# A change to a kernel

A Trainium2 kernel in raw Bass. Each change is traced through the code before it is run; then its result is given, and at the end why.

## The inputs

From the reference program:

~~~python
D_MODEL = 1024
BATCH = 1
SEQ = 256
DEPTH = 1
HEAD_DIM = 64
SWA_HEADS = 8
SWA_KV_HEADS = 2
SWA_GROUP = SWA_HEADS // SWA_KV_HEADS
WINDOW = 128
DIFF_HEADS = 4
DIFF_VDIM = 2 * HEAD_DIM
BLOCK = 128
D_FF = 2816
CONV_WIDTH = 3
RMS_EPS = 1e-6
NEG_INF = -1e30
SWA_Q = SWA_HEADS * HEAD_DIM
SWA_KV = SWA_KV_HEADS * HEAD_DIM
DIFF_QK = DIFF_HEADS * 2 * HEAD_DIM
DIFF_V = DIFF_HEADS * DIFF_VDIM
IN_COLS = SWA_Q + 2 * SWA_KV + 2 * DIFF_QK + DIFF_V + 2 * D_MODEL
MEM_LEN = 256
CONV_CH = 512
CONV_GROUPS = 8
MOBA_HEADS = 8
MOBA_HEAD_DIM = 64
MOBA_WIDTH = MOBA_HEADS * MOBA_HEAD_DIM
MOBA_BLOCK = 256
MOBA_TOPK = 3
MOBA_QCHUNK = 16
MEM_HEADS = 4
MEM_HEAD_DIM = 128
MEM_WIDTH = MEM_HEADS * MEM_HEAD_DIM
N_BRANCH = 3
IN_SPLITS = [CONV_CH, CONV_CH, CONV_CH, MOBA_WIDTH, MOBA_WIDTH, MOBA_WIDTH, MEM_WIDTH,
             D_MODEL, D_MODEL, D_MODEL]
IN_COLS_2 = sum(IN_SPLITS)
FFN_CONV_WIDTH = 3
EPS = 1e-6
_drawn_inputs = setup_inputs
def setup_inputs(seed=0):
    out = dict(first_inputs(seed))
    for name, value in second_inputs(seed + 1).items():
        if name != "x":
            out[name + "_2"] = value
    return out
def setup_inputs(seed=0):
    import zlib
    import numpy as np
    out = dict(_drawn_inputs(seed))
    spreads = {}
    factors = {'norm1_g': 8.0,
     'swa_sinks': 10.855,
     'diff_lambda': 2.778,
     'diff_subln_g': 8.0,
     'norm2_g': 6.901,
     'conv_b': 8.0,
     'g_mix_2': 3.044,
     'b_gate_2': 8.0,
     'conv_b_2': 24.376,
     'moba_q_gain_2': 32.643,
     'moba_k_gain_2': 31.266,
     'g_mem_2': 8.0,
     'memq_gain_2': 8.0,
     'memk_gain_2': 8.0,
     'g_ffn_2': 15.069,
     'ffn_conv_b_2': 21.249}
    for name, (base, spread) in spreads.items():
        noise = np.random.default_rng([zlib.crc32(name.encode()), seed]).standard_normal(out[name].shape)
        drawn = base * np.exp(spread * noise) if base else spread * noise
        out[name] = __import__('jax').numpy.asarray(drawn.astype(out[name].dtype))
    for name, factor in factors.items():
        out[name] = (out[name] * factor).astype(out[name].dtype)
    return out
~~~

## The kernel

This version passes the check below. Parts that the changes do not touch are left out, as marked.

~~~python
from contextlib import ExitStack
import numpy as np
import concourse.bass as bass
from concourse import mybir
ALU = mybir.AluOpType
ACT = mybir.ActivationFunctionType
F32 = mybir.dt.float32
F32R = mybir.dt.float32r
I32 = mybir.dt.int32
AX_X = mybir.AxisListType.X
P = 128
D = 1024
KT = D // P
S = 256
NT = S // P
# ... lines 16 to 21 left out
EPS = 1e-6
# ... lines 23 to 37 left out
        for _ in range(n):
# ... lines 39 to 42 left out
    after = {WIN1 + at: (a,) for a, at in enumerate((6, 8, 11, 14, 15, 16, 17, 18, 19, 20), 10)}
# ... lines 44 to 50 left out
MEMKV, WIN1, BR1, WO1, FFN1 = 0, 4, 21, 25, 29
# ... lines 52 to 66 left out
IN2 = [(k, c0 + 256 * i) for k, c0, n in (("q", 1536, 2), ("k", 2048, 2), ("v", 2560, 2), ("qm", 3072, 2),
                                           ("cc", 512, 2), ("cx", 1024, 2), ("cb", 0, 2), ("g", 3584, 12))
       for i in range(n)]
ITEMS1 = {4: ("swa", 0), 5: ("swa", 1), 6: ("swa", 2), 7: ("swa", 3),
          8: ("diff", 0), 9: ("diff", 1), 10: ("diff", 2), 11: ("diff", 3)}
ITEMS2 = {11: ("moba", 0), 13: ("moba", 1), 15: ("moba", 2), 17: ("moba", 3), 19: ("mem", 0), 21: ("mem", 1)}
ITEM_NO = {("swa", i): i for i in range(4)}
ITEM_NO.update({("diff", i): 4 + i for i in range(4)})
ITEM_NO.update({("moba", i): 8 + i for i in range(4)})
ITEM_NO.update({("mem", i): 12 + i for i in range(2)})
Y_TILE = {"swa": 0, "moba": 4}
SCORE_BANK, PT_BANKS, PV_BANK = 4, (3, 6), 7
TURN_BANK = 4
START_STEPS = ([(0, kt) for kt in range(3)] + [(1, kt) for kt in range(3)] + [(0, 3), (1, 3)]
# ... lines 81 to 92 stand in the diff
WIDE_BANKS = {("a", 0): (0, 6), ("g", 0): (1, 5), ("a", 1): (7, 4), ("g", 1): (2, 3)}
BCAST = 256
def landings(r):
    return r // RAW + (1 if r % RAW else 0)
def unit_banks(w):
# ... lines 98 to 104 left out
    if w >= WIN1 + FIRST and w < WIN2:
        return ((w - WIN1 - 1) % 3,)
    return (w % 3 if w >= WIN2 else w - WIN1 if w >= WIN1 else (w - WIN1) % 3,)
def build_evacuations():
    counts, done, last_in, before = {"act": 0, "dve": 0, "x1": 0, "x5": 0}, {}, {}, {}
# ... lines 110 to 117 left out
        before[w] = {last_in[b] for b in unit_banks(w) if b in last_in}
# ... lines 119 to 121 left out
EVACUATED, BANK_BEFORE = build_evacuations()
def item_spans(kind):
    return {"mem": [(1, 257), (257, 513)], "swa": [(0, 129), (129, 386)]}.get(kind, [(1, 129), (129, 385)])
# ... lines 125 to 127 left out
def two_blocks(nc, t, out):
    ctx = ExitStack()
    with ctx:
        base = [(nc.sbuf_base + 63) // 64 * 64]
        def place(name, shape, dt, at=None):
            n = int(np.prod(shape[1:])) * 4
            where = base[0] if at is None else at
            if at is None:
                base[0] += (n + 63) // 64 * 64
            return nc.alloc_sbuf_tensor_at(name, shape, dt, offset=where), where
# ... lines 138 to 144 stand in the diff
        vtok, _ = place("vtok", [P, NT, 640], F32)
        kmem, _ = place("kmem", [P, 4, S], F32)
        vmem, _ = place("vmem", [P, NT, 512], F32)
        yhi, y_at = place("yhi", [P, 12, S], F32R)
# ... lines 149 to 152 left out
        dist_i, _ = place("dist_i", [P, 384], I32, at=pt_at)
        lam_in, _ = place("lam_in", [P, 4, HD], F32, at=pt_at + 2048)
        dist_swa, _ = place("dist_swa", [P, 384], F32)
        dist_diff, _ = place("dist_diff", [P, 384], F32)
        causal, _ = place("causal", [P, 384], F32)
        vec, _ = place("vec", [P, NV], F32)
        ident, _ = place("ident", [P, P], F32)
        mean_d, _ = place("mean_d", [P, P], F32)
        mean_128, _ = place("mean_128", [P, P], F32)
        mean_64, _ = place("mean_64", [P, P], F32)
        small, _ = place("small", [P, 256], F32)
        std, _ = place("std", [P, N_STAT], F32)
# ... lines 165 to 171 stand in the diff
        spread_r, _ = place("spread_r", [P, S], F32)
        wide_hi, _ = place("wide_hi", [P, KT, WIDE], F32R, at=y_at + 8 * S * 4)
        wide_lo, _ = place("wide_lo", [P, KT, WIDE], F32R, at=y_at + 8 * S * 4 + KT * WIDE * 4)
        xt, _ = place("xt", [P, NT, D], F32, at=scratch_at)
        xn, _ = place("xn", [P, NT, D], F32, at=scratch_at + 8 * S * 4)
        gate, _ = place("gate", [P, 24, S], F32, at=scratch_at)
        tmp, _ = place("tmp", [P, KT, S], F32, at=scratch_at + 16 * S * 4)
        conv_c, _ = place("conv_c", [P, 4, S], F32, at=scratch_at + 12 * S * 4)
        conv_t, _ = place("conv_t", [P, 4, S], F32, at=scratch_at + 8 * S * 4)
        conv_u, _ = place("conv_u", [P, 4, S + 2], F32, at=scratch_at + 19 * S * 4)
        sq_lo, _ = place("sq_lo", [P, KT, S], F32, at=scratch_at)
        sq_mid, _ = place("sq_mid", [P, KT, S], F32, at=scratch_at + 8 * S * 4)
        fa, _ = place("fa", [P, 2, 2, S + 2], F32, at=scratch_at)
        fc, _ = place("fc", [P, 2, 2 * S], F32, at=scratch_at + 5 * 1024)
        fg, _ = place("fg", [P, 2, 2 * S], F32, at=scratch_at + 9 * 1024)
        fp, _ = place("fp", [P, 2, 2 * S], F32, at=scratch_at + 13 * 1024)
        cw, _ = place("cw", [P, 2, 4, 2], F32)
        fhi, _ = place("fhi", [P, 2, 2 * S], F32R, at=y_at)
        flo, _ = place("flo", [P, 2, 2 * S], F32R, at=y_at + 4096)
        ps = ctx.enter_context(nc.psum_tensor("ps", [P, 8, 512], F32))
# ... lines 192 to 194 left out
        mem, mhi, mlo = proj, yhi, ylo
        QA, KA, QD, KD = 0, (4, 13), 5, 9
        Q2, K2, QM = 0, 4, 8
# ... lines 198 to 204 stand in the diff
        sinks = small[:, 104:112]
        nmax, rsum, rinv = small[:, 112:116], small[:, 116:120], small[:, 120:124]
        neglam = small[:, 124:125]
        lam_d, lam_e, lam_s = small[:, 126:128], small[:, 128:130], small[:, 130:131]
        gdiff, gmoba, gmem = small[:, 131:132], small[:, 132:133], small[:, 133:134]
        eps = small[:, 134:135]
        eps_root = small[:, 140:141]
        rlam = small[:, 136:138]
# ... lines 213 to 216 left out
        def sem(name):
            if name not in sems:
                sems[name] = ctx.enter_context(nc.semaphore(name))
            return sems[name]
# ... lines 221 to 224 left out
        emptied = {"act": sem("emptied_by_act"), "dve": sem("emptied_by_dve"),
                   "x1": sem("x1_ready"), "x5": sem("x5_ready")}
        def unit_source(w):
            for name, first in (("w_o_2", WO2), ("branches_2", BR2), ("w_in_2", WIN2), ("w_out", WO1),
                                ("branches", BR1), ("w_in", WIN1), ("w_mem_kv_2", MEMKV)):
# ... lines 230 to 239 left out
        def _(sp):
            def load(r, src, it=0):
                if r == 0:
                    return
                if r >= RAW:
                    sp.wait_ge(raw_done, it * BODY + (r - RAW + 1))
                dst = raw[:, r % RAW:r % RAW + 1, :] if len(src.shape) == 3 else raw[:, r % RAW, :]
                sp.dma_start(dst, src).then_inc(landed[r % RAW], 16)
            sp.dma_start(vec[:, :], t["vectors"]).then_inc(sem("vec_landed"), 16)
            for q in range(4):
                sp.dma_start(mem[:, 2 * q:2 * q + 2, :].rearrange("p a b -> p (a b)"), t["mem_2"][:, 2 * S * q:2 * S * q + 2 * S])\
                    .then_inc(sem(f"first_landed{q}"), 16)
                sp.dma_start(raw[:, 0, 512 * q:512 * q + 512], unit_source(MEMKV)[:, 512 * q:512 * q + 512])\
                    .then_inc(sem(f"first_landed{q}"), 16)
            for r, (kind, n) in enumerate(PLAN):
                if r == 1:
                    sp.wait_ge(sem("first_landed1"), 32)
                if r == 2:
                    sp.wait_ge(sem("first_landed3"), 32)
                    sp.dma_start(xt[:, :, :], t["x_rows"].rearrange("(a p) b -> p a b", p=P)).then_inc(sem("xt_landed"), 16)
                    sp.wait_ge(landed[1], 16)
# ... lines 261 to 271 stand in the diff
                    load(r, t["w_ada"][n])
                elif not 0 <= c < 3 * FJ:
                    load(r, unit_source(n))
# ... lines 275 to 278 left out
                elif c == len(FFN_HEAD):
                    with sp.Fori(0, FFN_LOOPS) as it:
# ... lines 281 to 284 left out
            for u in range(4):
                sp.wait_ge(sem("x6_ready"), u + 1)
                sp.dma_start(out[u], x[:, 2 * u:2 * u + 2, :].rearrange("p a b -> p (a b)")).then_inc(sem("stored"), 16)
            sp.wait_ge(sem("stored"), 16 * 4)
# ... lines 289 to 331 left out
        def _(act):
# ... lines 333 to 336 left out
            def copy(dst, src, func=ACT.Copy, **kw):
                return nc.scalar.activation(dst, src, func, **kw)
# ... lines 339 to 354 left out
            def square(src, dst, i, ready=None):
                if ready is not None:
                    act.wait_ge(ready, i + 1)
                copy(dst[:, 2 * i:2 * i + 2, :], src[:, 2 * i:2 * i + 2, :], ACT.Square).then_inc(sem("sq_ready"), 1)
            def square_all(src, dst, ready=None):
                for i in range(4):
                    square(src, dst, i, ready)
            def root(name, preload=False, tokens=None):
# ... lines 363 to 369 stand in the diff
                if tokens is None:
                    copy(std[:, c:c + n], ps[:, bank, at:at + n], ACT.Sqrt, bias=eps).then_inc(sem(f"{name}_std"), 1)
                    return
                def of(columns, tt):
                    return columns.rearrange("p (c t h) -> p t c h", t=NT, h=heads)[:, tt]
                for tt in range(NT):
                    copy(of(std[:, c:c + n], tt), of(ps[:, bank, 0:n], tt), ACT.Sqrt, bias=tokens[:, tt:tt + 1])\
                        .then_inc(sem(f"{name}_std"), 1)
            def scaled_tile(name, c, gain):
# ... lines 379 to 381 left out
                copy(dst, x[:, c, :], ACT.Identity, scale=gain(c)).then_inc(sem("ghi_ready"), 1)
            def round_h(k, shift=None, src=tmp):
                for c in range(KT):
                    act.wait_ge(sem("scaled_ready"), KT * (k - 1) + c + 1)
                    if shift is None:
                        ins = copy(hhi[:, c, :], src[:, c, :])
                    else:
                        ins = copy(hhi[:, c, :], src[:, c, :], ACT.Identity, bias=shift[:, c:c + 1])
                    ins.then_inc(sem("hhi_ready"), 1)
            def empty(w, dst, src, func=ACT.Copy, **kw):
                act.wait_ge(gemm_done, w + 1)
                copy(dst, src, func, **kw).then_inc(emptied["act"], 1)
            def pair(bank):
                return bank.rearrange("p (a b) -> p a b", a=2)
            def first_tile(i):
# ... lines 397 to 399 left out
                src = ps[:, TURN_BANK + i // 2, S * (i % 2):S * (i % 2) + S]
# ... lines 401 to 403 left out
            def memory_tile(i):
                copy(mhi[:, i, :], mem[:, i, :], ACT.Identity, scale=col("g_mem_2", i)).then_inc(sem("mhi_ready"), 1)
# ... lines 406 to 410 left out
            def first_mean(tt):
                copy(xn[:, tt, :], xt[:, tt, :], ACT.Square, scale=D ** -0.5, accum_out=mean_sq[:, tt:tt + 1])\
                    .then_inc(sem("mean_sq"), 1)
            act.wait_ge(sem("const_made"), MADE_EPS)
            copy(small[:, 164:165], eps, ACT.Sigmoid)
# ... lines 416 to 425 left out
            round_unit(MEMKV + 1)
# ... lines 427 to 429 left out
            copy(eps_root, eps, ACT.Sqrt)
            act.wait_ge(sem("mean_sq"), NT)
            c_one = STAT["one"][0]
            copy(std[:, c_one:c_one + NT], mean_sq, ACT.Sqrt, bias=eps).then_inc(sem("one_std"), 1)
            act.wait_ge(sem("one_rstd"), 1)
            for tt in range(NT):
# ... lines 436 to 453 stand in the diff
            first_tile(7)
            def exps(item):
                kind, i = item
                n = ITEM_NO[item]
                act.wait_ge(sem("max_ready"), n + 1)
                for m in range(2):
                    for q, (a, b) in enumerate(item_spans(kind)):
                        src = ps[:, SCORE_BANK + m, a - 1:b - 1] if kind == "mem" else probs[:, m, a:b]
                        c = 2 * m + q
                        k = STAT["qm"][0] + 4 * i + c
                        ins = copy(probs[:, m, a:b], src, ACT.Exp, bias=nmax[:, c:c + 1], accum_out=rsum[:, c:c + 1],
                                   scale=rstd[:, k:k + 1] if kind == "mem" else 1.0)
                ins.then_inc(sem("exp_done"), 1)
            def empty_pt(item):
                act.wait_ge(sem("pt_done"), ITEM_NO[item] + 1)
                w = 512 if item[0] == "mem" else 384
                copy(pt[:, 0, 0:w], ps[:, PT_BANKS[0], 0:w]).then_inc(sem("pt0_ready"), 1)
                if item[0] in ("moba", "mem"):
                    copy(pt[:, 1, 0:w], ps[:, PT_BANKS[1], 0:w]).then_inc(sem("pt1_ready"), 1)
            def empty_pv(item):
                kind, i = item
                act.wait_ge(sem("pv_done"), ITEM_NO[item] + 1)
                if kind == "diff":
                    copy(proj[:, KD + i, :], ps[:, PV_BANK, 0:S], ACT.Square)
                    ins = copy(proj[:, QD + i, :], ps[:, PV_BANK, 0:S])
                elif kind == "mem":
# ... lines 480 to 491 left out
            for s in range(18):
# ... lines 493 to 498 left out
                if s >= 1:
                    w, k = WIN1 + s - 1, s - 1
                    kind, bank = IN1[k], ps[:, unit_banks(w)[0], :]
                    if kind == "qa":
                        empty(w, proj[:, QA + 2 * k:QA + 2 * k + 2, :], pair(bank), scale=HD ** -0.5)
# ... lines 504 to 509 left out
                    elif kind == "qd":
                        c = QD + 2 * (k - 3)
                        empty(w, proj[:, c:c + 2, :], pair(bank), scale=HD ** -0.5)
# ... lines 513 to 518 left out
                    else:
                        empty(w, gate[:, 2 * (k - 9):2 * (k - 9) + 2, :], pair(bank), ACT.Tanh, scale=0.5)
                if s == 1:
                    round_half(WIN1 + FIRST, 1)
                elif s not in ITEMS1 and s:
                    round_unit(WIN1 + s + AHEAD)
                if s == 4:
# ... lines 526 to 540 stand in the diff
                    for tt in range(NT):
                        c = STAT["mem"][0] + tt
                        act.wait_ge(emptied["act"], EVACUATED[MEMKV + 3][1])
                        copy(vmem[:, tt, :], vmem[:, tt, :], scale=rstd[:, c:c + 1]).then_inc(sem("vmem_scaled"), 1)
# ... lines 545 to 549 left out
            def square_last(src, dst, c, ready):
                act.wait_ge(sem(ready), c - 2)
                copy(dst[:, c, :], src[:, c, :], ACT.Square).then_inc(sem("sq_ready"), 1)
            def merge_and_project(b0, nbr, o0, k, name, gain):
# ... lines 554 to 560 left out
                for u in range(4):
                    round_unit(o0 + u + AHEAD)
                    if u == 2:
                        copy(eps_root, eps, ACT.Sqrt)
# ... lines 565 to 576 left out
            def round_merged(k, half):
                for i in range(2):
                    act.wait_ge(sem("merged"), 4 * k + 2 * half + i + 1)
                    c = 4 * half + 2 * i
                    copy(hhi[:, c:c + 2, :], mg[:, c:c + 2, :], scale=0.5).then_inc(sem("mghi_ready"), 1)
# ... lines 582 to 586 left out
            def ffn(f):
                w0 = FF[f]
                func = (ACT.Gelu, ACT.Silu)[f]
                def pad_a(c, j, b, it=0):
                    if f:
                        return
                    if j < 2 and isinstance(it, int):
                        act.wait_ge(sem("pads_ready"), 1)
                        for i in range(2):
                            act.wait_ge(sem("wide_a_scaled"), 2 * j + i + 1)
                            ins = copy(fa[:, b, i, 2:S + 2], fg[:, b, S * i:S * i + S], ACT.Identity,
                                       bias=shift_out[:, 4 * j + i:4 * j + i + 1])
# ... lines 599 to 616 left out
                def slot(c, kind, j, it=0):
# ... lines 618 to 620 left out
                    if f and c == 1:
                        act.wait_ge(sem("ffn2_spread"), 1)
                        copy(spread_r[:, :], ps[:, NORMS["ffn2"][3], BCAST:BCAST + S]).then_inc(sem("spread_r_ready"), 1)
# ... lines 624 to 642 left out
                            slot(len(FFN_HEAD) + c, kind, j, it)
                for c, (kind, j) in enumerate(FFN_TAIL):
                    slot(3 * FJ - len(FFN_TAIL) + c, kind, j)
            ffn(0)
# ... lines 647 to 654 stand in the diff
                    if kind in ("q", "k"):
                        act.wait_ge(gemm_done, w + 1)
                        copy(tmp[:, 2 * k:2 * k + 2, :], pair(bank), ACT.Square).then_inc(sem("qk_sq"), 1)
                        empty(w, proj[:, 2 * k:2 * k + 2, :], pair(bank))
                    elif kind == "v":
                        act.wait_ge(gemm_done, w + 1)
                        act.wait_ge(sem("mix_rstd"), 1)
                        for tt in range(NT):
                            r = STAT["mix"][0] + tt
                            ins = copy(vtok[:, tt, 256 * (k - 4):256 * (k - 4) + 256], bank[:, S * tt:S * tt + S],
                                       scale=rstd[:, r:r + 1])
                        ins.then_inc(emptied["act"], 1)
                    elif kind == "qm":
                        c = 2 * (k - 6)
                        act.wait_ge(gemm_done, w + 1)
                        copy(conv_t[:, c:c + 2, :], pair(bank), ACT.Square).then_inc(sem("qm_sq"), 1)
# ... lines 671 to 674 left out
                    elif kind == "g":
                        act.wait_ge(gemm_done, w + 1)
                        g = 2 * (k - 14)
                        copy(gate[:, g, :], bank[:, 0:S], ACT.Tanh, scale=0.5, bias=half_bg[:, g:g + 1])
                        empty(w, gate[:, g + 1, :], bank[:, S:2 * S], ACT.Tanh, scale=0.5, bias=half_bg[:, g + 1:g + 2])
                if s == 4:
                    root("final", preload=True)
                    act.wait_ge(sem("mix_scaled"), 1)
                    copy(std[:, STAT["mix"][0]:STAT["mix"][0] + NT], mix_mean, ACT.Sqrt, bias=eps)\
                        .then_inc(sem("mix_std"), 1)
                if s not in ITEMS2:
                    round_unit(WIN2 + s + AHEAD)
# ... lines 687 to 693 stand in the diff
                        if c % 2:
                            ins.then_inc(sem("sq_ready"), 1)
                if s == 5:
                    root("qk", tokens=eps_mix)
                if s == 6:
                    round_h(2)
                if s == 9:
                    root("qm", tokens=eps_mix)
                if s in (14, 15):
                    i = s - 14
                    act.wait_ge(emptied["dve"], EVACUATED[WIN2 + 12 + i][1])
                    copy(yhi[:, 2 * i:2 * i + 2, :], conv_t[:, 2 * i:2 * i + 2, :]).then_inc(sem("ychi_ready"), 1)
            merge_and_project(BR2, 3, WO2, 1, "x5_ready", gain=lambda c: col("g_ffn_2", c))
            root("ffn2")
            ffn(1)
        @block.vector
        def _(dve):
# ... lines 711 to 767 left out
            def invert(name, halves=1):
                c, n = STAT[name]
                dve.wait_ge(sem(f"{name}_std"), halves)
                V.reciprocal(rstd[:, c:c + n], std[:, c:c + n]).then_inc(sem(f"{name}_rstd"), 1)
            def spread(name, i=0):
                dve.wait_ge(sem(f"{name}_spread"), 1)
                _, heads, _, bank = NORMS[name]
                return pair(ps[:, bank + i, :]) if heads else ps[:, bank, BCAST:BCAST + S]
            def norm_h(k, scaled, shift=None, tmp=tmp):
                for c in range(KT + 2):
                    if c < KT:
                        scaled(c).then_inc(sem("scaled_ready"), 1)
                    if c >= 2:
# ... lines 781 to 787 left out
                        ins.then_inc(sem("hlo_ready"), 1)
# ... lines 789 to 799 left out
            def first_gain(i):
                fold_ada(i)
                dve.wait_ge(raw_done, RAW_OF["ada", i] + 1)
                V.scalar_tensor_tensor(out=gs1[:, i:i + 1], in0=mod[:, 8 + i:9 + i], scalar=1.0, in1=col("norm1_g", i),
                                       op0=ALU.add, op1=ALU.mult).then_inc(sem("first_gain"), 1)
            def first_low(i):
                dve.wait_ge(sem("hhi_ready"), i + 1)
                V.tensor_tensor(hlo[:, i, :], tmp[:, i, :], f32(hhi[:, i, :]), ALU.subtract).then_inc(sem("hlo_ready"), 1)
# ... lines 808 to 831 left out
            for i in range(2):
                V.tensor_tensor_reduce(out=lam_in[:, 2 * i, :], in0=lam_in[:, 2 * i, :], in1=lam_in[:, 2 * i + 1, :],
                                       scale=1.0, scalar=0.0, op0=ALU.mult, op1=ALU.add,
                                       accum_out=lam_d[:, i:i + 1]).then_inc(sem("lam_dots"), 1)
            dve.wait_ge(sem("const_made"), MADE_DIST)
            V.tensor_copy(dist_diff[:, :], dist_i[:, :]).then_inc(sem("dist_float"), 1)
            split_low(MEMKV + 1, fold=False)
            invert("one")
            dve.wait_ge(sem("cs_ready"), 1)
            first_gain(0)
            split_low(MEMKV + 2, fold=False)
            first_gain(1)
            split_low(MEMKV + 3, fold=False)
            first_low(0)
            first_gain(2)
            first_low(1)
            split_low(WIN1, fold=False)
# ... lines 849 to 854 stand in the diff
            first_gain(5)
            first_low(4)
            split_low(WIN1 + 3, fold=False)
            for i in (6, 7):
# ... lines 859 to 864 stand in the diff
                kind, i = item
                n = ITEM_NO[item]
                if kind == "mem":
                    dve.wait_ge(sem("scores_done"), n + 1)
                else:
# ... lines 870 to 880 left out
                    for m in range(2):
                        if kind == "moba":
                            for q, (a, b) in enumerate(item_spans(kind)):
                                c = STAT["qk"][0] + (i * NT + q) * 2 + m
                                ins = V.scalar_tensor_tensor(out=probs[:, m, a:b], in0=ps[:, SCORE_BANK + m, a - 1:b - 1],
                                                             scalar=rstd[:, c:c + 1], in1=causal[:, a - 1:b - 1],
                                                             op0=ALU.mult, op1=ALU.add)
                            continue
                        slope = {"swa": 2.0 ** -(2 * i + m + 1), "diff": 2.0 ** (-2 * (i + 1))}[kind]
                        dist = {"swa": dist_swa, "diff": dist_diff}[kind]
# ... lines 891 to 893 left out
                for q, (a, b) in enumerate(item_spans(kind)):
                    src = ps[:, SCORE_BANK:SCORE_BANK + 2, a - 1:b - 1] if kind == "mem" else probs[:, :, a:b]
# ... lines 896 to 925 left out
            def low_pv(item):
                kind, i = item
                if kind == "diff":
                    return
                dve.wait_ge(sem("yhi_ready"), ITEM_NO[item] + 1)
                if kind == "mem":
# ... lines 932 to 945 left out
            for s in range(18):
                if s not in ITEMS1 and s:
                    split_low(WIN1 + s + AHEAD)
# ... lines 949 to 961 stand in the diff
                        r = spread("diff", i)
                        c = slice(QD + 2 * i, QD + 2 * i + 2)
                        V.scalar_tensor_tensor(out=proj[:, c, :], in0=proj[:, c, :], scalar=gdiff, in1=r,
# ... lines 965 to 971 left out
            def merge(w, b, nbr, k, by_bank=False):
                r, half = b % nbr, b // nbr
                dve.wait_ge(sem("first_bank_done") if by_bank else gemm_done, k + 1 if by_bank else w + 1)
                for i, bank in enumerate(unit_banks(w)):
# ... lines 976 to 979 left out
                    if r == 0:
                        ins = V.scalar_tensor_tensor(out=mg[:, c:c + 2, :], in0=g, scalar=1.0, in1=pair(ps[:, bank, :]),
                                                     op0=ALU.add, op1=ALU.mult)
                        if i == 1:
                            ins.then_inc(emptied["dve"], 1)
                    else:
# ... lines 986 to 988 left out
                        if i == 1:
                            ins.then_inc(emptied["dve"], 1)
                            dve.wait_ge(emptied["dve"], EVACUATED[w][1])
# ... lines 992 to 1057 left out
            def ffn(f):
# ... lines 1059 to 1073 left out
                def convolve(j, b, it=0):
# ... lines 1075 to 1089 left out
                    for tap in range(3):
                        for c in range(2):
                            dst = fc[:, b, S * c:S * c + S]
                            src = fa[:, b, c, tap:tap + S]
                            if tap == 0:
                                V.tensor_scalar(dst, src, cw[:, b, 0, c:c + 1], cw[:, b, 3, c:c + 1],
                                                ALU.mult, ALU.add).then_inc(conv_step, 1)
# ... lines 1097 to 1159 left out
            for c in range(KT):
                if c % 2 == 0:
                    w_down_summed(0, c // 2)
                V.scalar_tensor_tensor(out=x[:, c, :], in0=ps[:, 4 + c // 2, S * (c % 2):S * (c % 2) + S],
                                       scalar=mod[:, 40 + c:41 + c], in1=x[:, c, :], op0=ALU.mult, op1=ALU.add)\
# ... lines 1165 to 1168 left out
            def mix_norm():
                c = STAT["final"][0]
                r = rstd[:, c:c + NT]
                invert("final")
                dve.wait_ge(sem("final_rstd"), 1)
                link(V.tensor_tensor(r_sq, r, r, ALU.mult))
                V.tensor_tensor(mix_mean, r_sq, ps[:, NORMS["mix"][2], SUMMED["mix"]:SUMMED["mix"] + NT], ALU.mult)\
                    .then_inc(sem("mix_scaled"), 1)
                dve.wait_ge(sem("mix_std"), 1)
                m = STAT["mix"][0]
                link(V.tensor_tensor(std_mix, std[:, c:c + NT], std[:, m:m + NT], ALU.mult))
                V.reciprocal(rstd[:, m:m + NT], std_mix).then_inc(sem("mix_rstd"), 1)
                link(V.tensor_tensor(eps_mix, std_mix, std_mix, ALU.mult))
                V.tensor_scalar(eps_mix, eps_mix, EPS, None, ALU.mult).then_inc(sem("eps_mix_made"), 1)
# ... lines 1183 to 1190 stand in the diff
                    for i in range(4):
                        sum_squares("final", SQUARES["final"], sq_mid, i)
# ... lines 1193 to 1204 stand in the diff
                    r = spread("final")
                    for c in range(KT):
                        ins = V.scalar_tensor_tensor(out=x[:, c, :], in0=x[:, c, :], scalar=col("final_g", c), in1=r,
                                                     op0=ALU.mult, op1=ALU.mult)
                    ins.then_inc(sem("x3_ready"), 1)
                if s == 6:
                    for i in range(2):
                        r = spread("qk", i)
# ... lines 1213 to 1215 left out
                    r = spread("mix")
                    norm_h(2, lambda c: V.scalar_tensor_tensor(out=tmp[:, c, :], in0=x[:, c, :], scalar=mix_gain(c), in1=r,
                                                               op0=ALU.mult, op1=ALU.mult))
                    dve.wait_ge(sem("hlo_ready"), 3 * KT)
                    link(V.memset(conv_u[:, :, 0:2], 0.0))
                if s == 9:
                    invert("qm", NT)
# ... lines 1223 to 1227 left out
                if kind == "cx":
                    c = slice(2 * (k - 10), 2 * (k - 10) + 2)
                    dve.wait_ge(emptied["act"], EVACUATED[WIN2 + 8 + (k - 10)][1])
                    V.tensor_tensor(conv_u[:, c, 2:S + 2], conv_c[:, c, :], bank, ALU.mult).then_inc(emptied["dve"], 1)
                if kind == "cb":
                    h = k - 12
                    dve.wait_ge(emptied["dve"], EVACUATED[w - 2][1])
                    for tap in range(3):
                        for i in range(2):
                            c = 2 * h + i
                            src, wt = conv_u[:, c, tap:tap + S], col("conv_w_2", 4 * tap + c)
# ... lines 1239 to 1245 left out
                    V.tensor_tensor(conv_t[:, c, :], conv_t[:, c, :], bank, ALU.mult).then_inc(emptied["dve"], 1)
# ... lines 1247 to 1256 left out
            for u in range(4):
                w = WO2 + u
                dve.wait_ge(gemm_done, w + 1)
                V.tensor_tensor(x[:, 2 * u:2 * u + 2, :], x[:, 2 * u:2 * u + 2, :], pair(ps[:, unit_banks(w)[0], :]),
                                ALU.add).then_inc(sem("x5_ready"), 1)
# ... lines 1262 to 1270 left out
            for u in range(4):
                w_down_summed(1, u)
                V.tensor_tensor(x[:, 2 * u:2 * u + 2, :], x[:, 2 * u:2 * u + 2, :], pair(ps[:, 4 + u, :]),
                                ALU.add).then_inc(sem("x6_ready"), 1)
        @block.tensor
        def _(pe):
            mm = nc.tensor.matmul
# ... lines 1278 to 1283 left out
            def begin(w):
# ... lines 1285 to 1288 left out
                for v in sorted(BANK_BEFORE.get(w, ())):
                    e, n = EVACUATED[v]
                    pe.wait_ge(emptied[e], n)
# ... lines 1292 to 1326 left out
            def both_channels(w, ready, bank=None, h=(hhi, hlo)):
                b = unit_banks(w)[0] if bank is None else bank
                for kt in range(KT):
                    pe.wait_ge(ready[0], ready[1] + (kt // ready[2]) + 1)
                    for i in range(2):
                        for n, (w_, a_) in enumerate(((whi, h[0]), (whi, h[1]), (wlo, h[0]))):
                            ins = mm(ps[:, b, S * i:S * i + S], wt(w_, w, kt, P * i, P, 256), a_[:, kt, :],
# ... lines 1334 to 1336 left out
            def statistics(name, src, ready=None):
                tiles, heads, bank, _ = NORMS[name]
                mean = mean_64[:, 0:P:64] if heads == 2 else (mean_128 if heads else mean_d)[:, 0:1]
                if name in SUMMED:
                    pe.wait_ge(sem(f"{name}_summed"), 1)
                    parts = (0, KT - 1) if name == "two" else (0,)
                    for c in parts:
                        if c:
                            pe.wait_ge(sem("sq_ready"), SQUARES["two"] + 5)
                        for tt in range(NT):
                            at = SUMMED[name] + tt
                            ins = mm(ps[:, bank, at:at + 1], src[:, c, P * tt:P * tt + P], mean,
                                     start=c == 0 and tt == 0, stop=c == parts[-1], skip_group_check=True)
                    ins.then_inc(sem(f"{name}_mean"), 1)
                    return
                for c in range(tiles):
                    if c % 2 == 0:
                        pe.wait_ge(ready[0], ready[1] + c // 2 + 1)
                    for tt in range(NT):
                        if heads:
# ... lines 1357 to 1363 stand in the diff
                tiles, heads, _, bank = NORMS[name]
                at = STAT[name][0]
                pe.wait_ge(sem(f"{name}_rstd"), 1)
                for c in range(first, tiles if heads else 1):
                    for tt in range(NT):
                        b, to = (bank + (c - first) // 2, S * (c % 2)) if heads else (bank, BCAST)
                        rows = P // (heads or 1)
                        for h in range(heads or 1):
                            k = at + (c * NT + tt) * (heads or 1) + h
                            dst = ps[rows * h:rows * h + rows, b, to + P * tt:to + P * tt + P]
                            column = rstd[:, k:k + 1].to_broadcast([P, rows])
                            if heads == 2:
                                ins = mm(dst, column, ident[:, :], start=True, stop=True)
                            else:
                                ins = nc.tensor.transpose(dst, column, ident[:, :])
                ins.then_inc(sem(f"{name}_spread"), 1)
            def first_units():
                begun = set()
                for w, kt in START_STEPS:
                    w += WIN1
# ... lines 1384 to 1389 stand in the diff
                    for i in range(1 if IN1[w - WIN1] == "kava" else 2):
                        ins = three(ps[:, b, S * i:S * i + S], wt(whi, w, kt, P * i, P, 256), wt(wlo, w, kt, P * i, P, 256),
                                    hhi[:, kt, :], hlo[:, kt, :], first and i == 0, last, skip_group_check=True)
                    if IN1[w - WIN1] == "kava":
                        for tt in range(NT):
# ... lines 1395 to 1400 left out
            def memory_values(u):
                w = MEMKV + 2 + u
# ... lines 1403 to 1411 left out
            for kt in range(KT):
# ... lines 1413 to 1417 left out
                for i in range(2):
                    for n, (w_, a_) in enumerate(((whi, mhi), (whi, mlo), (wlo, mhi))):
                        ins = mm(ps[:, unit_banks(MEMKV)[0], S * i:S * i + S], wt(w_, MEMKV, kt, P * i, P, 256), a_[:, kt, :],
                                 start=kt == 0 and i == 0 and n == 0, stop=kt == KT - 1 and n == 2, skip_group_check=True)
            ins.then_inc(gemm_done, 1)
            begin(MEMKV + 1)
            for half in range(2):
                by_rows(MEMKV + 1, half, (mhi, mlo))
            pe.wait_ge(sem("const_made"), MADE_MATRICES)
            for tt in range(NT):
                pe.wait_ge(sem("xn_ready"), tt + 1)
                for c in range(KT):
                    at = S * (c % 2) + P * tt
                    ins = nc.tensor.transpose(ps[:, TURN_BANK + c // 2, at:at + P], xn[:, tt, P * c:P * c + P], ident[:, :])
# ... lines 1432 to 1438 stand in the diff
                if n:
                    pe.wait_ge(sem("exp_done"), n)
                if kind == "diff" and i == 0:
                    pe.wait_ge(emptied["act"], EVACUATED[WIN1 + 6][1])
                if kind == "swa" and i == 0:
                    pe.wait_ge(emptied["act"], EVACUATED[WIN1 + 2][1])
                if kind == "moba" and i == 0:
                    pe.wait_ge(sem("qk_ready"), 2)
                if kind == "mem" and i == 0:
                    pe.wait_ge(emptied["act"], EVACUATED[WIN2 + 7][1])
                    pe.wait_ge(sem("kmem_ready"), 2)
                    pe.wait_ge(sem("vmem_scaled"), NT)
                for m in range(2):
# ... lines 1452 to 1454 left out
                    elif kind == "diff":
# ... lines 1456 to 1458 left out
                    else:
                        q, k = proj[:, QM + 2 * i + m, :], kmem[:, 2 * i + m, :]
                    first = 256 if kind == "mem" else 128
                    b = SCORE_BANK + m
                    mm(ps[:, b, 0:first], q[:, 0:P], k[:, 0:first], start=True, stop=True)
                    ins = mm(ps[:, b, first:first + 256], q[:, P:2 * P], k[:, 0:256], start=True, stop=True)
                ins.then_inc(sem("scores_done"), 1)
            def turn_probs(item):
                kind, i = item
                n = ITEM_NO[item]
# ... lines 1469 to 1474 stand in the diff
                for m in range(1 if kind == "diff" else 2):
                    b = PT_BANKS[m]
                    if kind == "mem":
# ... lines 1478 to 1480 left out
                    for src, dst in blocks:
                        ins = nc.tensor.transpose(ps[:, b, dst:dst + P], probs[:, m, src:src + P], ident[:, :])
                ins.then_inc(sem("pt_done"), 1)
            def values(item):
# ... lines 1485 to 1487 left out
                if kind != "diff":
# ... lines 1489 to 1492 left out
                if kind == "diff" and i == 0:
                    pe.wait_ge(emptied["act"], EVACUATED[WIN1 + 8][1])
                if kind == "moba" and i == 0:
                    pe.wait_ge(emptied["act"], EVACUATED[WIN2 + 5][1])
                for m in range(1 if kind == "diff" else 2):
                    if kind == "swa":
                        o, v = ps[64 * m:64 * m + 64, PV_BANK, 0:S], vtok[:, :, 512 + 64 * (i // 2):576 + 64 * (i // 2)]
                    elif kind == "diff":
# ... lines 1501 to 1523 left out
            for s in range(FIRST, 17):
# ... lines 1525 to 1540 left out
                if s == 13:
                    statistics("diff", proj[:, KD:KD + 4, :], (sem("yhi_ready"), 6))
# ... lines 1543 to 1566 left out
            def ffn(f):
# ... lines 1568 to 1584 left out
                def up(c, kind, j, it=0):
# ... lines 1586 to 1594 left out
                    if f == 0 and c == 5:
                        both_channels(w, (sem("hlo_ready"), KT, 1), bank)
                        return
                    if c == 0:
                        pe.wait_ge(emptied["x5"], EVACUATED[WO2 + 2][1])
# ... lines 1600 to 1639 left out
            for s in range(26):
# ... lines 1641 to 1643 left out
                h = (ghi, glo) if kind in ("q", "k", "v", "qm") else (hhi, hlo)
# ... lines 1645 to 1649 left out
                if s == 0:
                    begin(w)
                    both_channels(w, (sem("glo_ready"), KT, 1), h=h)
                    continue
# ... lines 1654 to 1668 stand in the diff
                    broadcast("mix")
                    broadcast("final")
                if s == 8:
                    pe.wait_ge(sem("x3_ready"), 1)
                    statistics("qm", conv_t, (sem("qm_sq"), 0))
# ... lines 1674 to 1679 left out
def kernel(**inputs):
# ... lines 1681 to 1690 left out
    def row_units(w):
        return w.reshape(FJ, 2, P, D).transpose(0, 2, 1, 3).reshape(FJ, P, UNIT)
    def ada_units(w):
        u = w.T.reshape(6, KT, P, D)
# ... lines 1695 to 1699 left out
    arrays = {
# ... lines 1701 to 1710 left out
        "w_up_2": column_units(a["w_up_2"]),
        "w_down_2": row_units(a["w_down_2"]),
        "vectors": np.concatenate([doubled.get(n, a[n]).reshape(-1, P) for n in _VECTORS]).T,
# ... lines 1714 to 1720 stand in the diff
    nc = bacc.Bacc("TRN2", target_bir_lowering=False, num_devices=1, dynamic_dma_scratch_size=2048)
    feeds, tensors = {}, {}
    for name, v in arrays.items():
# ... lines 1724 to 1728 left out
    return r.results[0]["out"].reshape(4, P, 2, S).transpose(3, 0, 2, 1).reshape(1, S, D)
~~~

## The check

Each version is built for the chip and then run in the instruction-level simulator with its race detector on. The run must end, and the outputs must be finite and agree with the reference within bounds. A version can fail by a data race, a semaphore race, a deadlock, NaN or inf, wrong values, a read of memory that it has not written, or a refusal by the build. The simulator fills memory that was never written with NaN and refuses most reads of bytes that still belong to an earlier tile.

## Change 1, to the kernel above

~~~diff
--- before.py
+++ after.py
@@ -81,12 +81,13 @@
                + [(2, kt) for kt in range(4)] + [(0, 4), (1, 4), (2, 4)] + [(3, kt) for kt in range(5)]
                + [(w, kt) for kt in (5, 6, 7) for w in range(FIRST)])
 NORMS = {"mem": (KT, 0, 3, 3), "one": (KT, 0, 6, 6), "two": (KT, 0, 4, 4), "final": (KT, 0, 3, 6), "mix": (KT, 0, 3, 3),
-         "ffn2": (KT, 0, 3, 3), "memk": (4, 1, 4, 4), "diff": (4, 1, 4, 4), "qk": (8, 2, 4, 4), "qm": (4, 1, 6, None)}
+         "ffn2": (KT, 0, 3, 3), "memk": (4, 1, 3, 6), "diff": (4, 1, 4, 4), "qk": (8, 2, 4, 4), "qm": (4, 1, 6, None)}
 STAT, N_STAT = {}, 0
 for _name, (_tiles, _heads, _, _) in NORMS.items():
     STAT[_name] = (N_STAT, NT * (_tiles * _heads or 1))
     N_STAT += STAT[_name][1]
 SUMMED = {"two": 0, "final": 0, "mix": 2, "ffn2": 0}
+ROWS_AT = {"mem": 16}
 SQUARES = {"two": 0, "final": 5, "mix": 9, "ffn2": 13}
 LAST_TILE_BANK = 3
 WIDE = S + 2
@@ -138,7 +139,8 @@
         raw, _ = place("raw", [P, RAW, UNIT], F32)
         whi, _ = place("whi", [P, SPLIT, UNIT], F32R)
         wlo, _ = place("wlo", [P, SPLIT, UNIT], F32R)
-        x, _ = place("x", [P, KT, S], F32)
+        x, x_at = place("x", [P, KT, S], F32)
+        msq, _ = place("msq", [P, KT, S], F32, at=x_at)
         hhi, _ = place("hhi", [P, KT, S], F32R)
         hlo, _ = place("hlo", [P, KT, S], F32R)
         proj, _ = place("proj", [P, 14, S], F32)
@@ -165,7 +167,6 @@
         rstd, _ = place("rstd", [P, N_STAT], F32)
         _, scratch_at = place("scratch", [P, 24, S], F32)
         cs, _ = place("cs", [P, D], F32)
-        memt, _ = place("memt", [P, NT, D], F32, at=scratch_at + 16 * S * 4)
         memk_sq, _ = place("memk_sq", [P, 4, S], F32, at=probs_at)
         ghi, _ = place("ghi", [P, KT, S], F32R, at=y_at + 8 * S * 4)
         glo, _ = place("glo", [P, KT, S], F32R, at=y_at + 16 * S * 4)
@@ -198,7 +199,7 @@
         mod = small[:, 0:48]
         gs1, gs2 = small[:, 48:56], small[:, 56:64]
         half_bg = small[:, 64:88]
-        mean_sq, mem_sq = small[:, 88:90], small[:, 152:154]
+        mean_sq = small[:, 88:90]
         fgm, eps_mem, eps_mix = small[:, 144:152], small[:, 154:156], small[:, 156:158]
         c_columns, c_sigmoid, shift_out = small[:, 165:173], small[:, 173:181], small[:, 181:189]
         std_mix, r_sq, mix_mean = small[:, 158:160], small[:, 160:162], small[:, 162:164]
@@ -261,11 +262,8 @@
                 if r == 3:
                     sp.wait_ge(sem("xt_landed"), 16)
                 if (kind, n) == ("w", WIN1 + 13):
+                    sp.wait_ge(sem("mem_mean"), 1)
                     sp.dma_start(x[:, :, :].rearrange("p a b -> p (a b)"), t["x"]).then_inc(sem("x_landed"), 16)
-                if (kind, n) == ("w", WIN1 + 9):
-                    sp.wait_ge(sem("hlo_ready"), KT)
-                    sp.dma_start(memt[:, :, :], t["mem_rows"].rearrange("(a p) b -> p a b", p=P))\
-                        .then_inc(sem("memt_landed"), 16)
                 f = 1 if n >= FFN2 else 0
                 c = n - FF[f]
                 if kind == "ada":
@@ -363,7 +361,7 @@
                 if preload:
                     copy(eps_root, eps, ACT.Sqrt)
                 (c, n), (_, heads, bank, _) = STAT[name], NORMS[name]
-                at = SUMMED.get(name, 0)
+                at = ROWS_AT[name] if name in ROWS_AT else SUMMED.get(name, 0)
                 act.wait_ge(sem(f"{name}_mean"), 1)
                 if tokens is not None:
                     act.wait_ge(sem("eps_mem_made" if name == "memk" else "eps_mix_made"), 1)
@@ -436,18 +434,23 @@
                 copy(xn[:, tt, :], xt[:, tt, :], scale=rstd[:, c_one + tt:c_one + tt + 1]).then_inc(sem("xn_ready"), 1)
             round_unit(MEMKV + 2)
             memory_keys(0)
+            copy(msq[:, :, :], mem[:, 0:KT, :], ACT.Square).then_inc(sem("mem_squares"), 4)
             round_unit(MEMKV + 3)
             first_tile(0)
             first_tile(1)
             memory_keys(1)
+            act.wait_ge(emptied["act"], EVACUATED[MEMKV + 1][1])
+            copy(memk_sq[:, :, :], kmem[:, :, :], ACT.Square).then_inc(sem("memk_sq"), 2)
             round_unit(WIN1)
             first_tile(2)
             memory_values(0)
             round_unit(WIN1 + 1)
             first_tile(3)
+            root("mem")
             memory_values(1)
             round_unit(WIN1 + 2)
             first_tile(4)
+            root("memk", tokens=eps_mem)
             round_unit(WIN1 + 3)
             first_tile(5)
             first_tile(6)
@@ -526,15 +529,7 @@
                     act.wait_ge(sem("lam_dots"), 2)
                     copy(lam_e, lam_d, ACT.Exp).then_inc(sem("lam_exp"), 1)
                 attention(ITEMS1, s, WIN1 + s + AHEAD)
-                if s == 13:
-                    act.wait_ge(sem("memt_landed"), 16)
-                    for tt in range(NT):
-                        copy(memt[:, tt, :], memt[:, tt, :], ACT.Square, scale=D ** -0.5,
-                             accum_out=mem_sq[:, tt:tt + 1]).then_inc(sem("mem_mean"), 1)
                 if s == 14:
-                    act.wait_ge(sem("mem_mean"), NT)
-                    c = STAT["mem"][0]
-                    copy(std[:, c:c + NT], mem_sq, ACT.Sqrt, bias=eps).then_inc(sem("mem_std"), 1)
                     root("diff")
                 if s == 16:
                     act.wait_ge(sem("mem_rstd"), 1)
@@ -647,8 +642,6 @@
             for c in range(KT):
                 scaled_tile("x2_ready", c, lambda c: fgm[:, c:c + 1])
             for s in range(27):
-                if s == 2:
-                    root("memk", tokens=eps_mem)
                 if s >= 1:
                     w, k = WIN2 + s - 1, s - 1
                     kind, bank = IN2[k][0], ps[:, unit_banks(w)[0], :]
@@ -687,7 +680,6 @@
                 attention(ITEMS2, s, WIN2 + s + AHEAD)
                 if s == 0:
                     square_all(x, sq_mid)
-                    copy(memk_sq[:, :, :], kmem[:, :, :], ACT.Square).then_inc(sem("memk_sq"), 2)
                 if s == 1:
                     for c in range(KT):
                         ins = copy(sq_lo[:, c, :], x[:, c, :], ACT.Square, scale=col("final_g", c))
@@ -849,6 +841,10 @@
             first_gain(3)
             first_low(2)
             split_low(WIN1 + 1, fold=False)
+            c_mem = STAT["mem"][0]
+            invert("mem")
+            V.scalar_tensor_tensor(out=eps_mem, in0=std[:, c_mem:c_mem + NT], scalar=EPS, in1=std[:, c_mem:c_mem + NT],
+                                   op0=ALU.mult, op1=ALU.mult).then_inc(sem("eps_mem_made"), 1)
             first_gain(4)
             first_low(3)
             split_low(WIN1 + 2, fold=False)
@@ -859,6 +855,7 @@
                 first_gain(i)
                 first_low(i - 1)
             first_low(7)
+            invert("memk", NT)
             fold_ada(8)
             fold_ada(9)
             def scores(item):
@@ -949,13 +946,17 @@
                 if s - 2 in ITEMS1:
                     low_pv(ITEMS1[s - 2])
                 attention(ITEMS1, s, WIN1 + s + AHEAD)
+                if s == 2:
+                    for i in range(2):
+                        r = spread("memk", i)
+                        V.scalar_tensor_tensor(out=kmem[:, 2 * i:2 * i + 2, :], in0=kmem[:, 2 * i:2 * i + 2, :],
+                                               scalar=gmem, in1=r,
+                                               op0=ALU.mult, op1=ALU.mult).then_inc(sem("kmem_ready"), 1)
                 if s == 5:
                     dve.wait_ge(sem("lam_exp"), 1)
                     link(V.tensor_tensor(lam_s, lam_e[:, 0:1], lam_e[:, 1:2], ALU.subtract))
                     link(V.tensor_scalar(neglam, lam_s, LAM_INIT, -1.0, ALU.add, ALU.mult))
                 if s == 14:
-                    invert("mem")
-                    V.tensor_scalar(eps_mem, mem_sq, EPS, EPS, ALU.add, ALU.mult).then_inc(sem("eps_mem_made"), 1)
                     invert("diff")
                 if s == 15:
                     for i in range(2):
@@ -1183,8 +1184,6 @@
             for s in range(27):
                 if s == 4:
                     mix_norm()
-                if s == 2:
-                    invert("memk", NT)
                 if s not in ITEMS2:
                     split_low(WIN2 + s + AHEAD)
                 if s == 0:
@@ -1193,12 +1192,6 @@
                 if s == 1:
                     for i in range(4):
                         sum_squares("mix", SQUARES["mix"], sq_lo, i)
-                if s == 3:
-                    for i in range(2):
-                        r = spread("memk", i)
-                        V.scalar_tensor_tensor(out=kmem[:, 2 * i:2 * i + 2, :], in0=kmem[:, 2 * i:2 * i + 2, :],
-                                               scalar=gmem, in1=r,
-                                               op0=ALU.mult, op1=ALU.mult).then_inc(sem("kmem_ready"), 1)
                 if s == 5:
                     invert("qk", NT)
                 if s == 7:
@@ -1357,7 +1350,8 @@
                             at = (c * NT + tt) * heads
                             ins = mm(ps[:, bank, at:at + heads], src[:, c, P * tt:P * tt + P], mean, start=True, stop=True)
                         else:
-                            ins = mm(ps[:, bank, tt:tt + 1], src[:, c, P * tt:P * tt + P], mean,
+                            at = ROWS_AT[name] + tt
+                            ins = mm(ps[:, bank, at:at + 1], src[:, c, P * tt:P * tt + P], mean,
                                      start=c == 0 and tt == 0, stop=c == KT - 1, skip_group_check=True)
                 ins.then_inc(sem(f"{name}_mean"), 1)
             def broadcast(name, first=0):
@@ -1384,6 +1378,8 @@
                     if w not in begun:
                         begin(w)
                         begun.add(w)
+                        if w == WIN1 + 3:
+                            pe.wait_ge(sem("memk_std"), NT)
                     pe.wait_ge(sem("hlo_ready"), kt + 1)
                     b = unit_banks(w)[0]
                     first, last = kt == 0, kt == KT - 1
@@ -1432,7 +1428,10 @@
             ins.then_inc(sem("x_turned"), 1)
             memory_values(0)
             memory_values(1)
+            statistics("mem", msq, (sem("mem_squares"), 0))
+            statistics("memk", memk_sq, (sem("memk_sq"), 0))
             first_units()
+            broadcast("memk")
             def score_maps(item):
                 kind, i = item
                 n = ITEM_NO[item]
@@ -1469,6 +1468,7 @@
                 pe.wait_ge(sem("probs_ready"), n + 1)
                 if n == 0:
                     pe.wait_ge(emptied["act"], EVACUATED[WIN1 + 3][1])
+                    pe.wait_ge(sem("kmem_ready"), 2)
                 if n:
                     pe.wait_ge(sem("pt0_ready"), n)
                     pe.wait_ge(sem("pt1_ready"), two_map_items(n - 1) if n - 1 < 4 or n - 1 >= 8 else 4)
@@ -1654,15 +1654,10 @@
                 if s == 8:
                     pe.wait_ge(sem("hlo_ready"), 3 * KT)
                 slot(w, ITEMS2, s, halves)
-                if s == 1:
-                    statistics("memk", memk_sq, (sem("memk_sq"), 0))
-                if s == 2:
-                    broadcast("memk")
                 if s == 3:
                     statistics("mix", sq_lo)
                     statistics("final", sq_mid)
                 if s == 4:
-                    pe.wait_ge(sem("kmem_ready"), 2)
                     statistics("qk", tmp, (sem("qk_sq"), 0))
                 if s == 5:
                     broadcast("qk", first=4)
@@ -1714,7 +1709,6 @@
         "x": channel_major(a["x"]),
         "x_rows": a["x"][0],
         "mem_2": channel_major(a["mem_2"]),
-        "mem_rows": a["mem_2"][0],
         "swa_sinks": a["swa_sinks"],
         "diff_lambda": a["diff_lambda"],
     }
~~~

### Trace

1. Hunks in order.
 - `NORMS["memk"]` moves from banks 4/4 to 3/6. New `ROWS_AT = {"mem": 16}`.
 - `msq` aliases `x`. `memt` and `mem_sq` go.
 - SP: the `x` load waits for `mem_mean` 1. The `memt` load and its `hlo_ready` wait go.
 - `root` takes its column from `ROWS_AT`.
 - ACT prologue: `msq` square (+4), `memk_sq` square (+2), `root("mem")`, `root("memk", tokens=eps_mem)`. The old ACT blocks go.
 - DVE: `invert("mem")` and `eps_mem` after `split_low(WIN1 + 1)`, `invert("memk", NT)` after `first_low(7)`, `kmem` scaling at s == 2 of the first loop.
 - PE: `statistics("mem")`, `statistics("memk")`, `first_units()`, `broadcast("memk")`. A `memk_std` wait precedes `WIN1 + 3`, and a `kmem_ready` wait sits in `turn_probs`. The later calls go.
 - Host: `mem_rows` is dropped with its only reader.

2. `msq`. ACT writes `copy(msq[:, :, :], mem[:, 0:KT, :], ACT.Square).then_inc(sem("mem_squares"), 4)`. PE waits at c = 0, 2, 6 for 1, 2, 4, all met by the one +4. Is `x` loaded over it too soon? SP waits for `mem_mean` 1, and PE raises it on the last mean matmul, after every `msq` read. Can that wait hang? `statistics("mem")` needs the memory units and the squares, while `WIN1 + 13` is much later in the load order. This closes.

3. Values. For `mem`, PE accumulates 8 tiles into bank 3, columns 16 and 17, with `start` only at c = 0, tt = 0. The Trainium skill's PSUM page says that this flag clears the bits of the whole bank, so column 17's first matmul overwrites. `memk` then uses start on columns 0 to 7: bits are cleared but data stays, so columns 16 and 17 survive. `root("mem")` reads `at:at + n` = 16:18, the right place. `eps_mem` becomes std * EPS * std = (mean + EPS) * EPS, the old value. This closes.

4. `memk_sq` at `probs_at`. It takes 4096 bytes. The mem span ends at 513, so two rows of `probs` take at least 4104 bytes, and the square does not reach `pt`. The first score write to `probs` waits on PE scores, issued after the statistics. ACT waits for `EVACUATED[MEMKV + 1]` before squaring `kmem`. Other early writers of `probs`, if any, are in lines left out.

5. Deadlock. ACT reaches `root("mem")` after `first_tile(3)` and needs PE past `memory_values(1)`. Those units were rounded before `first_tile(0)` on ACT and split on DVE before `first_low(0)`. DVE's `invert("mem")` needs `round_unit(WIN1 + 1)`, which is before the root on ACT, and `first_gain(4)` follows it. ACT's `first_tile(4)` comes after the root, so no cycle. PE's `WIN1 + 3` wait sits after START_STEPS with kt up to 4, so it needs `first_tile(4)`, and ACT issues that just before `root("memk")`. The memk root needs `memk_mean`, issued before `first_units`, and `eps_mem_made`. `memk_std` rises once per tt, to 2. No cycle.

6. Banks 6 and 7. The broadcast writes c // 2 + 6. ACT's `first_tile(4..7)` reads them earlier. DVE's `invert("memk", NT)` follows `first_low(7)`, which waits for `hhi_ready` 8, so the tiles are read. DVE reads them with `spread`, raises `kmem_ready` twice, and PE's first `turn_probs` waits for 2 before bank 6 and, through queue order, before bank 7 in `values`. The removed wait before `qk` guarded banks 4 and 5, no longer used by `memk`. This closes. `kmem`'s in-place scaling is behind `memk_sq` through the mean, root and spread chain. Where `gmem` is made is left out, so its being ready at s == 2 cannot be settled.

7. Bank 3 itself. Who reads it while PE still writes? PE's order is:
 `statistics("mem", msq, (sem("mem_squares"), 0))`
 `statistics("memk", memk_sq, (sem("memk_sq"), 0))`
 The first ends with `mem_mean` = 1. ACT's `root("mem")` waits only for `mem_mean` 1 and then reads `ps[:, 3, 16:18]` on all 128 partitions. PE's second call waits for `memk_sq` 1, then 2. ACT raised that by 2 before `round_unit(WIN1)`, well ahead of `root("mem")`, so it may be satisfied at once. PE then issues eight matmuls into bank 3, columns 0 to 7, on all partitions.

8. Does anything order that read against those writes? PE's next wait on ACT in this region is `pe.wait_ge(sem("memk_std"), NT)` in `first_units`, after the eight writes. ACT's next wait on `memk_mean` is in `root("memk")`, after the read. Neither side waits. The bytes differ, so is it harmless? The Trainium skill's PSUM page says that a TensorE write and a ScalarE read in one bank and quadrant collide even at disjoint columns, and asks for guarding by bank × quadrant. The separation by `ROWS_AT` does not satisfy that.

9. Can timing hide it? ACT needs `memory_values(0)`, one rounding and `first_tile(3)` before the root, while PE runs the whole last memory unit. If ACT arrives first, `mem_mean` releases its read just as PE starts the memk matmuls. If ACT is late, they do not overlap, yet still nothing orders them. The other pair on bank 3 is arranged differently: `statistics("mix")` comes before `statistics("final")`, and the first reader is `root("final")`, which waits on the later mean. `memk` and `mem` have no such arrangement. The new guard for `WIN1 + 3` covers only the next writer.

10. Other operands: ACT and DVE do the PSUM accesses, PE only writes PSUM, and each DVE instruction has one PSUM tensor at most (`in1=r`). The new matmuls have F32 on both sides. These close.

11. Weighing. Values, order of increments and slots hold. The one located fault is the unordered PE write and ACT read of bank 3, which a checker by bank reports on any schedule, and a checker by overlap only on some. A checker by bytes alone would let it through. A late `gmem` stays unseen. The forecast is a PSUM bank conflict, with real doubt left about how strictly the bank is watched.

Verdict before the run: it fails with a data race (chance of passing: 43 in 100).

### Result

The version failed with a data race.

~~~text
PsumBankConflict: PSUM bank conflict (core 0): Activation READ(ps) and the earlier PE WRITE(ps) both use PSUM bank 3, partitions 0-31, and nothing orders them: the earlier instruction is PE instruction #240 and engine Activation is only synchronized with PE instructions through #232.
Prior Instruction I-3589 :  PE Matmult out=[dt.float32@ps_set+1543:[[4096, 128], [1, 1]]] in=[dt.float32@mean_128_73_set:[[128, 128], [1, 1]], dt.float32@memk_sq_80_set+896:[[1024, 128], [1, 128]]] start_tensor_calc=True stop_tensor_calc=True tile_size=(128, 128) tile_position=(0, 0)  update:S[memk_mean]++1
Current Instruction I-660 : ACT Activation wait:S[mem_mean]>=1 out=[dt.float32@std_76_set:[[68, 128], [1, 2]]] in=[dt.float32@ps_set+1552:[[4096, 128], [1, 2]], dt.float32@small_75_set+134:[[256, 128], [1, 1]], 1, 0] func=ActivationFunctionType.Sqrt  update:S[mem_std]++1
~~~

## Trying a fix

Steps 7 to 9 found it: PE #240, the last `memk` matmul, writes bank 3 at column 7; Activation's `mem_mean` wait covers PE only through #232 before its read from column 16. The read must follow `memk_mean`, since `memk_std` already holds back bank 3's next writer.

~~~diff
--- before.py
+++ after.py
@@ -447,4 +447,5 @@
             round_unit(WIN1 + 1)
             first_tile(3)
+            act.wait_ge(sem("memk_mean"), 1)
             root("mem")
             memory_values(1)
~~~

The wait places Activation's read of columns 16 and 17 after all eight `memk` matmuls. It cannot close a cycle through the squares: both `memk_sq` counts are raised earlier on Activation. Later starts clear bits, not those sums, as `mix` before `final` already relies on. The single `memk_mean` increment also still satisfies `root("memk")`. Remaining risks are in unprinted lines: when `gmem` is made, and any early writer of `probs`, which shares bytes with `memk_sq`. Chance of passing: 80 in 100.

The patched version passed the check.

The run confirms that, in the simulator, ordering the read of columns 16 and 17 behind `memk_mean` ends the conflict and opens no deadlock; the patched version was not run on a chip. It cures the fault and keeps every part of the change. It gives up the overlap of that read with the `memk` matmuls, which was the fault. A PE wait for `mem_std` before `statistics("memk", ...)` would be another place, so the try's "must follow `memk_mean`" is too strict: the read could also come before the `memk` matmuls. That variant was not run.

## Why change 1 failed

The deciding rule is in the message: a TensorE write and a ScalarE read in one bank and quadrant that nothing orders are a conflict, even at disjoint columns; the Trainium skill's PSUM page says that the two at once collide. Before the change `mem` had no sums in PSUM: ACT made them in `mem_sq` with `accum_out`, and `memk` used bank 4. On a chip, if the two overlap in time, the read can return wrong data with a `PSUM_COLLISION` error; not run.

The trace in hindsight. The forecast was right, and steps 7 and 8 decided it.

Step 8 has one false claim, "PE's next wait on ACT in this region is" the `memk_std` wait. The `memk` statistics themselves wait for `memk_sq` 1 and 2, as step 7 says; ACT raises it before the read, so the finding stands. Step 2 lists waits at "c = 0, 2, 6" and leaves out c = 4, which waits for 3.

The result settles step 11's doubt about how strictly the bank is watched: disjoint columns are refused. The `gmem` question in step 6 and the early writers of `probs` in step 4 rested on left-out lines; the patched version has both unchanged and passed, so the check accepts them.

To carry over. When a change puts two PE results in one PSUM bank at disjoint columns, check that, where they share a quadrant, the read of the first result is ordered against every PE write of the second, for example after the last of them or before the first. A bank and quadrant conflict ignores columns.
